# A change to a kernel

A Trainium2 kernel in raw Bass. Each change is traced through the code before it is run; then its result is given, and at the end why.

## The inputs

From the reference program:

~~~python
D_MODEL = 1024
BATCH = 1
SEQ = 512
DEPTH = 1
DEC_BATCH = 1
DEC_SEQ = 1024
PAST_LEN = 128
GRID_W = 64
N_Q_HEADS = 8
N_KV_HEADS = 2
GQA_GROUP = N_Q_HEADS // N_KV_HEADS
HEAD_DIM = 64
ATTN_WIDTH = N_Q_HEADS * HEAD_DIM
KV_WIDTH = N_KV_HEADS * HEAD_DIM
ROPE_THETA = 10000.0
Q_BLOCK = 128
M_HEADS = 4
M_HEAD_DIM = 128
M_WIDTH = M_HEADS * M_HEAD_DIM
M_CHUNK = 64
N_GATE_PRE = 4 * M_HEADS
D_FF = 2816
CONV_W = 3
EPS = 1e-6
IN_SIZES = (ATTN_WIDTH, KV_WIDTH, KV_WIDTH,
            M_WIDTH, M_WIDTH, M_WIDTH, M_WIDTH,
            N_GATE_PRE,
            D_MODEL, D_MODEL)
D_IN = ATTN_WIDTH + 2 * KV_WIDTH + 4 * M_WIDTH + N_GATE_PRE + 2 * D_MODEL
kernel_name = "hybrid_axial_gqa_mlstm_convffn_encoder"
_drawn_inputs = setup_inputs
def setup_inputs(seed: int = 0) -> dict:
    key = jax.random.key(seed)
    ks = jax.random.split(key, 24)
    f32 = jnp.float32
    def w(k, shape, fan_in):
        return jax.random.normal(k, shape, f32) * (fan_in ** -0.5)
    def gain(k, shape):
        return 1.0 + 0.05 * jax.random.normal(k, shape, f32)
    kb = jax.random.split(ks[17], 4)
    fbias = jnp.linspace(3.0, 6.0, M_HEADS, dtype=f32)
    b_if = jnp.concatenate([
        0.1 * jax.random.normal(kb[0], (M_HEADS,), f32),
        fbias + 0.1 * jax.random.normal(kb[1], (M_HEADS,), f32),
        0.1 * jax.random.normal(kb[2], (M_HEADS,), f32),
        fbias + 0.1 * jax.random.normal(kb[3], (M_HEADS,), f32)])
    b_if = jnp.tile(b_if[None], (DEPTH, 1))
    return {
        "x_prompt": jax.random.normal(ks[0], (BATCH, SEQ, D_MODEL), f32),
        "x_sample": jax.random.normal(ks[1], (DEC_BATCH, DEC_SEQ, D_MODEL), f32),
        "norm_mix_pre": gain(ks[2], (DEPTH, D_MODEL)),
        "w_in": w(ks[3], (DEPTH, D_MODEL, D_IN), D_MODEL),
        "b_if": b_if,
        "q_norm": gain(ks[4], (DEPTH, HEAD_DIM)),
        "k_norm": gain(ks[5], (DEPTH, HEAD_DIM)),
        "mlstm_norm": gain(ks[6], (DEPTH, M_WIDTH)),
        "w_attn_o": w(ks[7], (DEPTH, ATTN_WIDTH, D_MODEL), ATTN_WIDTH),
        "w_mlstm_o": w(ks[8], (DEPTH, M_WIDTH, D_MODEL), M_WIDTH),
        "w_out": w(ks[9], (DEPTH, D_MODEL, D_MODEL), D_MODEL),
        "norm_mix_post": gain(ks[10], (DEPTH, D_MODEL)),
        "norm_ffn_pre": gain(ks[11], (DEPTH, D_MODEL)),
        "w_up": w(ks[12], (DEPTH, D_MODEL, 2 * D_FF), D_MODEL),
        "conv_w": w(ks[13], (DEPTH, CONV_W, D_FF), CONV_W),
        "conv_b": 0.01 * jax.random.normal(ks[14], (DEPTH, D_FF), f32),
        "w_down": w(ks[15], (DEPTH, D_FF, D_MODEL), D_FF),
        "norm_ffn_post": gain(ks[16], (DEPTH, D_MODEL)),
    }
def setup_inputs(seed=0):
    import zlib
    import numpy as np
    out = dict(_drawn_inputs(seed))
    spreads = {}
    factors = {'q_norm': 8.0, 'k_norm': 8.0, 'conv_b': 8.0, 'mlstm_norm': 2.683}
    for name, (base, spread) in spreads.items():
        noise = np.random.default_rng([zlib.crc32(name.encode()), seed]).standard_normal(out[name].shape)
        drawn = base * np.exp(spread * noise) if base else spread * noise
        out[name] = __import__('jax').numpy.asarray(drawn.astype(out[name].dtype))
    for name, factor in factors.items():
        out[name] = (out[name] * factor).astype(out[name].dtype)
    return out
~~~

## The kernel

This version passes the check below. Parts that the changes do not touch are left out, as marked.

~~~python
from contextlib import ExitStack
import concourse.bass as bass
from concourse import mybir
F32 = mybir.dt.float32
F32R = mybir.dt.float32r
ACT = mybir.ActivationFunctionType
ALU = mybir.AluOpType
AX_X = mybir.AxisListType.X
P = 128
D = 1024
KD = D // P
SEG_TILES = (4, 8)
NT = sum(SEG_TILES)
TOK = NT * P
CH = 512
NCH = TOK // CH
# ... lines 17 to 22 left out
MH, MD = 4, 128
MW = MH * MD
# ... lines 25 to 31 left out
N_GATE = 4 * MH
COL_GA = COL_GATE + N_GATE
Q_SCALE = HEAD ** -0.5
NEG = -1.0e30
SEG_OF_CHUNK = [(0, 4), (4, 12), (4, 12)]
A_GROUPS = 4
def ring(i, c):
    return 2 * i + c, c % 2, i + c // 2
def mm3(pe, out, w_hi, w_lo, x_hi, x_lo, first, last, **kw):
    pe.matmul(out, w_hi, x_hi, start=first, stop=False, **kw)
    pe.matmul(out, w_lo, x_hi, start=False, stop=False, **kw)
    return pe.matmul(out, w_hi, x_lo, start=False, stop=last, **kw)
def norm_and_qkv(nc, k):
    with ExitStack() as ctx:
        def sb(name, shape, dt=F32):
            return ctx.enter_context(nc.sbuf_tensor(name, shape, dt))
        used = []
        def sem(name):
            used.append(ctx.enter_context(nc.semaphore(name)))
            return used[-1]
        fill = k.fill
        WQ = QKV + N_GATE
        wq_hi = sb("wqkv_hi", [P, KD, WQ], F32R)
        wq_lo = sb("wqkv_lo", [P, KD, WQ], F32R)
        raw = sb("wqkv_raw", [P, 4, WQ])
        gain = sb("mix_gain", [P, D])
        qk_gain = sb("qk_gain", [P, NHEADS_QK, HEAD])
        head_gain = sb("head_gain", [P, 2, HEAD])
        cos = sb("cos", [P, NT, HEAD // 2])
# ... lines 61 to 68 stand in the diff
        qk_n = sb("qk_n", [P, NHEADS_QK, HEAD])
        rot_a = sb("rot_a", [P, NHEADS_QK, HEAD // 2])
        rot_b = sb("rot_b", [P, NHEADS_QK, HEAD // 2])
        qk_r = sb("qk_r", [P, NHEADS_QK, HEAD])
        qkT_hi, qkT_lo = (sb(f"qkT_{s}", [P, 2, QK // P, P], F32R) for s in ("hi", "lo"))
        stat = sb("stat", [P, 8])
        qstat = sb("qstat", [P, 4, NHEADS_QK])
        pT2 = ctx.enter_context(nc.psum_tensor("pT", [P, 2, CH], F32))
        pT = pT2[:, :, :].rearrange("p b (a t) -> p (b a) t", t=P)
        fill.pZ = pT2
        pQ = ctx.enter_context(nc.psum_tensor("pQ", [P, 2, D], F32))
        pR = ctx.enter_context(nc.psum_tensor("pR", [P, KD, P], F32))
        gain_in, const_in = sem("mix_gain_in"), sem("const_in")
        w_in = [sem(f"qkv_w_in{b}") for b in range(4)]
        w_hi_done, w_split = sem("qkv_w_hi_done"), sem("qkv_w_split")
        x_in = [sem(f"x_in{b}") for b in range(2)]
        squared, rooted, rs_ready = sem("squared"), sem("rooted"), sem("rs_ready")
        x_scaled, x_turned = sem("x_scaled_s"), sem("x_turned")
        h_hi_done, h_lo_done = sem("h_hi_done"), sem("h_lo_done")
        h_out, v_out, qkT_out = ([sem(f"{n}{b}") for b in range(2)] for n in ("h_out", "v_out", "qkT_out"))
        qkv_done, qk_squared, qk_summed = sem("qkv_done"), sem("qk_squared"), sem("qk_summed")
        qk_rooted, qk_rs, qk_normed = sem("qk_rooted"), sem("qk_rs"), sem("qk_normed")
        v_copied, v_split, gates_placed = sem("v_copied"), sem("v_split_a"), sem("gates_placed")
        qk_gained, half_a, qk_rot = sem("qk_gained"), sem("half_a"), sem("qk_rot")
        qk_turned, qkT_copied, qkT_split = sem("qk_turned"), sem("qkT_copied"), sem("qkT_split")
        gates_kept, gates_zero = sem("gates_kept"), sem("gates_zero")
# ... lines 95 to 97 left out
        tile_of_h = [x.rearrange("(a p) t -> p a t", p=P) for x in (k.h_hi, k.h_lo)]
# ... lines 99 to 101 left out
        def h_tile(t):
            if t < CH // P:
                return fill.h_hi[:, 0:KD, cols(t)], fill.h_lo[:, 0:KD, cols(t)]
            return h_hi[t % 2][:, :, :], h_lo[t % 2][:, :, :]
# ... lines 106 to 164 left out
        def _(act):
# ... lines 166 to 181 left out
            def qk_stats(t):
# ... lines 183 to 195 left out
                act.activation(g_pad[:, b, :].rearrange("p (a d n) -> p d a n", a=2, d=2)[:, :, :, 0:MH],
# ... lines 197 to 210 left out
            act.dma_start(gain[:, :], k.norm_mix_pre.partition_broadcast(P)).then_inc(gain_in, 16)
# ... lines 212 to 241 left out
        def _(dve):
# ... lines 243 to 246 left out
            def scale(t):
# ... lines 248 to 253 left out
                dve.scalar_tensor_tensor(out=xs[:, b, :], in0=x_t[:, b, :], scalar=stat[:, 4 + b:5 + b],
                                         in1=gain[:, :], op0=ALU.mult, op1=ALU.mult).then_inc(x_scaled, 1)
# ... lines 256 to 259 left out
            def qk_norm(t):
# ... lines 261 to 272 left out
                dve.tensor_tensor(qk_n[:, :, :], pQ[:, b, 0:QK].rearrange("p (h d) -> p h d", d=HEAD),
                                  qstat[:, 2, :].unsqueeze(2).to_broadcast([P, NHEADS_QK, HEAD]),
                                  ALU.mult).then_inc(qk_normed, 1)
                dve.wait_ge(qk_normed, t + 1)
                dve.tensor_tensor(qk_n[:, :, :], qk_n[:, :, :], qk_gain[:, :, :], ALU.mult).then_inc(qk_gained, 1)
# ... lines 278 to 283 left out
            dve.wait_ge(gain_in, 16)
# ... lines 285 to 296 left out
            for h0, h1, g, factor in ((0, NQ, 0, Q_SCALE), (NQ, NHEADS_QK, 1, 1.0)):
                dve.tensor_scalar(qk_gain[:, h0:h1, :], head_gain[:, g:g + 1, :].to_broadcast([P, h1 - h0, HEAD]),
                                  factor, None, ALU.mult).then_inc(gain_scaled, 1)
# ... lines 300 to 316 left out
        def _(pool):
            pool.wait_ge(const_in, 64)
            for t in range(NT):
# ... lines 320 to 326 left out
                pool.tensor_tensor(rot_a[:, :, :], x0, c_row, ALU.mult).then_inc(half_a, 1)
                pool.tensor_tensor(rot_b[:, :, :], x1, s_row, ALU.mult).then_inc(half_a, 1)
# ... lines 329 to 334 left out
                pool.tensor_tensor(rot_a[:, :, :], x0, s_row, ALU.mult).then_inc(half_a, 1)
                pool.tensor_tensor(rot_b[:, :, :], x1, c_row, ALU.mult).then_inc(rot_free, 1)
# ... lines 337 to 366 left out
                pe.wait_ge(qk_rot, 2 * t + 2)
                pe.wait_ge(gates_placed, t + 1)
                if t:
                    pe.wait_ge(qkT_split, t)
                    pe.wait_ge(gates_kept, t)
                for a in range(QK // P):
                    pe.transpose(pR[:, a, :], qk_r[:, 2 * a:2 * a + 2, :].rearrange("p h d -> p (h d)"),
                                 k.ident[:, :])
                pe.transpose(pR[:, QK // P, :], g_pad[:, t % 2, :], k.ident[:, :]).then_inc(qk_turned, 1)
            turn_x(0)
            turn_x(1)
            project(0)
            for t in range(NT):
                if t + 2 < NT:
                    turn_x(t + 2)
                if t == NT - 1:
                    fill.run(pe, KD)
                    turn_qk(t - 1)
                else:
                    project(t + 1, t - 1 if t else None)
            fill.run(pe, KD)
            turn_qk(NT - 1)
            fill.run(pe, KD * A_GROUPS - fill.begun)
    return used
def units_by_slot(n, slots, front=0):
    out = [(i + 1) * (n - front) // slots - i * (n - front) // slots for i in range(slots)]
# ... lines 393 to 399 stand in the diff
        def sem(name):
            return ctx.enter_context(nc.semaphore(name))
        self.k, self.slots, self.pZ, self.begun, self.asked = k, self.SLOTS, None, 0, self.KEPT
# ... lines 403 to 415 stand in the diff
            out.append(list(range(done // KD, (done + n) // KD)))
            done += n
        return out
    def place(self, g):
        cc, i = divmod(g, self.PASS)
        return cc, cc // NCH * self.PASS + i
    def frees(self, j):
        cc, kt = divmod(j - self.slots, KD)
        return KD * ((cc + 1) * self.PASS - 1) + kt
    def load_w(self, sp, g):
        if g >= self.groups:
            return
        _, tile = self.place(g)
        col = COL_GA + (tile - 4 * MH) * P if tile >= 4 * MH else COL_M + tile * P
        if g >= 2:
            sp.wait_ge(self.split, g - 1)
        sp.dma_start(self.raw[:, g % 2], self.k.w_in.rearrange("(t p) n -> p t n", p=P)[:, :, col:col + P])\
          .then_inc(self.w_in[g % 2], 16)
    def load_h(self, sp, j):
        cc, kt = divmod(j, KD)
        c, s = cc % NCH, j % self.slots
        if j >= self.slots:
            c0, kt0 = divmod(j - self.slots, KD)
            if kt0 == KD - 1:
# ... lines 440 to 447 stand in the diff
            self.asked += 1
    def store(self, sp, g):
        cc, tile = self.place(g)
        c = cc % NCH
        sp.wait_ge(self.kept, g + 1)
        sp.dma_start(self.k.zT[tile * P:(tile + 1) * P, c * CH:(c + 1) * CH], self.z_st[:, g % self.OUT, :])\
          .then_inc(self.z_out[g % self.OUT], 16)
    def wait_stores(self, sp, groups):
        for b in range(self.OUT):
            sp.wait_ge(self.z_out[b], 16 * len(range(b, groups, self.OUT)))
    def high(self, act, g):
        if g >= self.groups:
            return
        act.wait_ge(self.w_in[g % 2], 16 * (g // 2 + 1))
        if g >= 2:
            act.wait_ge(self.product, g - 1)
        act.activation(self.w_hi[:, g % 2], self.raw[:, g % 2], ACT.Copy).then_inc(self.hi_done, 1)
    def low(self, dve, g):
        if g >= self.groups:
            return
        dve.wait_ge(self.hi_done, g + 1)
        dve.tensor_tensor(self.w_lo[:, g % 2], self.raw[:, g % 2], self.w_hi[:, g % 2].bitcast(F32),
                          ALU.subtract).then_inc(self.split, 1)
    def keep(self, act, g):
        act.wait_ge(self.product, g + 1)
        if g >= self.OUT:
            act.wait_ge(self.z_out[g % self.OUT], 16 * (g // self.OUT))
        act.activation(self.z_st[:, g % self.OUT, :], self.pZ[:, g % 2, :], ACT.Copy).then_inc(self.kept, 1)
    def unit(self, pe, x):
        g, kt = divmod(x, KD)
        cc, i = divmod(g, self.PASS)
        b, j = g % 2, KD * cc + kt
        s = j % self.slots
        if kt == 0:
            pe.wait_ge(self.split, g + 1)
            if g >= 2:
                pe.wait_ge(self.kept, g - 1)
# ... lines 485 to 491 stand in the diff
            done.then_inc(self.h_free, 1)
    def run(self, pe, n):
        for x in range(self.begun, self.begun + n):
            self.unit(pe, x)
        self.begun += n
def attention(nc, k):
    with ExitStack() as ctx:
        def sb(name, shape, dt=F32):
            return ctx.enter_context(nc.sbuf_tensor(name, shape, dt))
        used = []
        def sem(name):
            used.append(ctx.enter_context(nc.semaphore(name)))
            return used[-1]
        H2 = HEAD
        fill = k.fill
        fill.pZ = ctx.enter_context(nc.psum_tensor("pZ_a", [P, 2, CH], F32))
        UNITS = [(g, c, NQ // NKV * g + j) for g in range(NKV) for c in range(NCH) for j in range(NQ // NKV)]
        KT = [SEG_OF_CHUNK[c][1] - SEG_OF_CHUNK[c][0] for _, c, _ in UNITS]
        STEPS = [(u, s) for u in range(len(UNITS)) for s in range(KT[u] // 2)]
        NU, NS = len(UNITS), len(STEPS)
        FIRST = [STEPS.index((u, 0)) for u in range(NU)] + [NS]
        LEAD = 4
        PIECES = [[] for _ in range(NS + LEAD)]
        BEGUN = [0]
        for u in range(NU):
            at = range(FIRST[u - 1] - 3, FIRST[u] - 3) if u else range(-LEAD, -LEAD + 1)
# ... lines 518 to 522 left out
        DUE = units_by_slot(fill.groups // 2 * KD - START, NS + LEAD, front=6)
        ENDS = fill.ends(START, DUE + [sum(LAST_PART)])
        q_st, q_m = sb("q_stack", [P, 3, CH], F32R), sb("q_max", [P, 3, CH], F32R)
        k_st, k_m = sb("k_stack", [P, TOK], F32R), sb("k_low", [P, TOK], F32R)
# ... lines 527 to 536 left out
        gi, gf, t0, t1 = (sb(f"gate_{n}", [R, TOK]) for n in ("gi", "gf", "t0", "t1"))
# ... lines 538 to 559 left out
        def slots():
# ... lines 561 to 586 left out
        def _(sp):
            def load_q(u):
# ... lines 589 to 593 left out
                for dst, src in ((q_st[0:H2, b, :], k.qk_hi), (q_st[H2:P, b, :], k.qk_lo), (q_m[0:H2, b, :], k.qk_hi)):
                    sp.dma_start(dst.bitcast(F32), src[h * H2:(h + 1) * H2, cols]).then_inc(q_in[b], 16)
            def load_k(g, s):
                cols = slice(0, CH) if s == 0 else slice(CH, TOK)
                rows = slice((NQ + g) * H2, (NQ + g + 1) * H2)
                for dst, src in ((k_st[0:H2, cols], k.qk_hi), (k_st[H2:P, cols], k.qk_hi), (k_m[0:H2, cols], k.qk_lo)):
                    sp.dma_start(dst.bitcast(F32), src[rows, cols]).then_inc(kv_in[s], 16)
# ... lines 601 to 618 left out
            for q, g, dst in ((0, 0, bias_i), (0, 1, bias_f), (1, 2, bias_i), (1, 3, bias_f)):
                sp.dma_start(dst[32 * q:32 * q + MH, :],
                             k.b_if[g * MH:(g + 1) * MH].rearrange("(p a) -> p a", a=1)).then_inc(bias_in, 16)
            seg1, half_way = FIRST[NQ // NKV], FIRST[NU // 2]
            for i in slots():
# ... lines 624 to 626 left out
                if i == seg1:
                    sp.wait_ge(scored, 2 * seg1)
                    load_k(1, 0)
                    sp.wait_ge(weighed, seg1)
                    load_v(1, 0)
                if i == half_way - 1:
                    sp.wait_ge(scored, 2 * half_way)
                    load_k(1, 1)
                if i == half_way:
                    sp.wait_ge(weighed, half_way)
                    load_v(1, 1)
                for u in ending(i - 3):
                    store_a(u)
                for g in ended_before(i):
                    fill.load_w(sp, g + 4)
                    fill.store(sp, g)
                fill.load_ready(sp, START + sum(DUE[:i + LEAD]))
                if i == SCANS_FROM + 2 * 12:
                    sp.wait_ge(g_dve, 11)
                    for d in range(2):
                        sp.dma_start(k.negA[d * MH:(d + 1) * MH, :], gf[32 * d:32 * d + MH, :]).then_inc(scans_out, 16)
            for g in ended_before(NS):
                fill.load_w(sp, g + 4)
                fill.store(sp, g)
            fill.load_ready(sp, START + sum(DUE))
            store_a(NU - 1)
# ... lines 653 to 659 stand in the diff
        @block.gpsimd
        def _(pool):
            pool.memset(k_m[H2:H2 + 1, :].bitcast(F32), -1.0).then_inc(fixed, 1)
            pool.wait_ge(fixed, 1)
            pool.memset(ones[:, :], 1.0).then_inc(fixed, 1)
            pool.wait_ge(fixed, 2)
            for i, (u, s) in enumerate(STEPS):
                pool.wait_ge(exped, 2 * (i + 1))
                if s == 0:
                    if u >= 2:
                        pool.wait_ge(summed, u - 1)
                    pool.tensor_copy(acc[:, u % 2, :], probs[:, i % 2, :]).then_inc(added_up, 1)
                else:
                    pool.wait_ge(added_up, i)
                    pool.tensor_tensor(acc[:, u % 2, :], acc[:, u % 2, :], probs[:, i % 2, :], ALU.add).then_inc(added_up, 1)
        @block.scalar
        def _(act):
            def exp(i):
                if i >= 2:
                    act.wait_ge(lo_done, i - 1)
                    act.wait_ge(added_up, i - 1)
                for a in range(2):
                    act.wait_ge(scored, 2 * i + a + 1)
                    act.activation(probs[:, i % 2, a * CH:(a + 1) * CH], pS[:, a, :], ACT.Exp).then_inc(exped, 1)
            def keep_hi(i):
                act.wait_ge(exped, 2 * (i + 1))
# ... lines 686 to 712 left out
            for i in slots():
# ... lines 714 to 729 left out
            for bank, n0, n1 in halves:
                for d in range(2):
                    act.activation(k.floor[:, d, n0:n1, :],
                                   gate_banks[1][bank][:, 0:(n1 - n0) * R].rearrange("p (t r) -> p t r", r=R)[:, :, 32 * d:32 * d + MH],
# ... lines 734 to 736 left out
        def _(dve):
# ... lines 738 to 765 left out
            def invert(u):
# ... lines 767 to 771 left out
                dve.tensor_tensor(rwide[:, :, :], wide_ones, rinv[:, :].unsqueeze(2).to_broadcast([P, 4, P]),
                                  ALU.mult).then_inc(widened, 1)
            def normalise(u):
# ... lines 775 to 778 left out
                dve.tensor_tensor(o_out[:, u % 2, :], o_sum[:, u % 2, :], pD[0:H2, :], ALU.mult).then_inc(normed, 1)
            def scan(out_t, data1, op1, n):
                s0, s1 = ((0, SEG_TILES[0] * P), (SEG_TILES[0] * P, TOK))[n // 2]
                if n % 2 == 0:
                    dve.tensor_tensor_scan(out_t[0:32, s0:s1], g_ones[0:32, 0:s1 - s0], data1[0:32, s0:s1], 0.0,
                                           ALU.mult, op1).then_inc(g_dve, 1)
                else:
                    rev = slice(s1 - 1, s0 - 1 if s0 else None, -1)
                    dve.tensor_tensor_scan(out_t[32:64, rev], g_ones[32:64, 0:s1 - s0], data1[32:64, rev], 0.0,
                                           ALU.mult, op1).then_inc(g_dve, 1)
            def gate_scans(n):
# ... lines 790 to 802 left out
                elif n == 10:
                    dve.wait_ge(g_dve, 10)
                    dve.tensor_scalar(gf[:, :], t0[:, :], -1.0, None, ALU.mult).then_inc(g_dve, 1)
# ... lines 806 to 808 left out
            for dst in (bias_i, bias_f):
                dve.memset(dst[:, :], 0.0).then_inc(bias_zero, 1)
# ... lines 811 to 813 left out
            for i in slots():
# ... lines 815 to 837 left out
            for bank, n0, n1 in halves:
                for d in range(2):
                    last = dve.tensor_copy(k.a_col[:, d, n0:n1, :],
                                           gate_banks[0][bank][:, 0:(n1 - n0) * R].rearrange("p (t r) -> p t r", r=R)[:, :, 32 * d:32 * d + MH])
# ... lines 842 to 844 left out
        def _(pe):
# ... lines 846 to 911 left out
            for i in slots():
# ... lines 913 to 927 left out
                    turn_inverse(u)
                half_done = len(PIECES[i + LEAD]) // 2
                for u, p in PIECES[i + LEAD][:half_done]:
                    piece(u, p)
                project(due // 3)
                for u, p in PIECES[i + LEAD][half_done:]:
                    piece(u, p)
            project(LAST_PART[0])
            sums(NU - 1)
            project(LAST_PART[1])
            turn_inverse(NU - 1)
            project(LAST_PART[2])
            pe.wait_ge(exped, 2 * NS)
            pe.wait_ge(g_dve, 12)
            turn_gates(gi, gate_banks[0])
            turn_gates(t0, gate_banks[1])
    return used
def mlstm(nc, k):
    with ExitStack() as ctx:
        def sb(name, shape, dt=F32):
            return ctx.enter_context(nc.sbuf_tensor(name, shape, dt))
        used = []
        def sem(name):
            used.append(ctx.enter_context(nc.semaphore(name)))
            return used[-1]
        fill = k.fill
        fill.pZ = ctx.enter_context(nc.psum_tensor("pZ_m", [P, 2, CH], F32))
        RING, MRING = 3, 4
        raw = sb("m_raw", [P, 2, 3, CH])
        negA = sb("negA_rows", [P, 2, TOK])
        negA_m = sb("negA_masked", [P, MRING, P])
        k.m_T = sb("m_T", [P, MH, TOK])
        q_hi, q_lo = sb("mq_hi", [P, TOK], F32R), sb("mq_lo", [P, TOK], F32R)
        k_hi, k_lo = sb("mk_hi", [P, TOK], F32R), sb("mk_lo", [P, TOK], F32R)
        v_hi, v_lo = sb("mv_hi", [P, NT, MD], F32R), sb("mv_lo", [P, NT, MD], F32R)
        ones = sb("m_ones", [P, 2])
        w_all = sb("w_all", [P, RING, CH])
        w_hi, w_lo = sb("mw_hi", [P, RING, CH], F32R), sb("mw_lo", [P, RING, CH], F32R)
        w_sum = sb("w_sum", [P, 2, 2, CH])
        num = sb("h_num", [P, 2, CH])
        floor_c = sb("floor_c", [P, 4, 2, 4])
        part = sb("h_part", [P, 2, 4, MD])
        a_head = sb("a_head", [P, 2, NT])
        h_c, ss, rs = sb("h_chunk", [P, 4, MD]), sb("n_squares", [P, 4]), sb("n_rs", [P, 4])
        power, guarded = sb("n_power", [P, 4]), sem("n_guarded")
        gain, half_gain = sb("m_gain", [P, MH]), sb("m_half_gain", [P, MH])
        o_t = sb("o_gate", [P, CH])
        pS = ctx.enter_context(nc.psum_tensor("pMS", [P, 2, CH], F32))
        pN = ctx.enter_context(nc.psum_tensor("pMN", [P, 2, CH], F32))
        pV = ctx.enter_context(nc.psum_tensor("pMV", [P, 2, 4, MD], F32))
        fixed, masked = sem("m_fixed"), sem("masked")
        raw_in, neg_in = [sem(f"m_raw_in{b}") for b in range(2)], [sem(f"neg_in{c}") for c in range(NCH)]
        hi_qk, split, a_ready = sem("m_hi"), sem("m_split"), sem("a_ready")
        v_turned, v_hi_done, v_split = sem("v_turned"), sem("v_hi_done"), sem("v_split")
        scored, decayed, multiplied = sem("m_scored"), sem("decayed"), sem("multiplied")
        hi_done, lo_done, weighed = sem("w_hi_done"), sem("w_lo_done"), sem("m_weighed")
        cleared, added_up = sem("w_sum_cleared"), sem("w_sum_added")
        den_done, den_read = sem("den_done"), sem("den_read")
        copied_f, copied_b, steps = sem("copied_f"), sem("copied_b"), sem("m_steps")
        h_turned, scaled, added = sem("h_turned"), sem("m_scaled"), sem("m_added")
        squared, rooted, n_scaled, n_turned, gated = (sem("n_squared"), sem("n_rooted"), sem("n_scaled"),
                                                      sem("n_turned"), sem("n_gated"))
        gain_in, gain_half, o_in, o_ready, gate_ready = (sem("m_gain_in"), sem("m_gain_half"), sem("o_in"),
                                                         sem("o_ready"), sem("o_gate_ready"))
        block = ctx.enter_context(nc.Block())
        STEPS = [(c, i) for c in range(NCH) for i in range(*SEG_OF_CHUNK[c])]
        ONE = []
        for s, (c, i) in enumerate(STEPS):
            r = i - 4 * c
            if r <= 3:
                ONE.append((s, 0, max(r, 0), 4, r if r >= 0 else None))
            if r >= 0:
                ONE.append((s, 1, 0, min(r, 3) + 1, r if r <= 3 else None))
        NS, NI = len(STEPS), len(ONE)
        LAST = [max(m for m, x in enumerate(ONE) if STEPS[x[0]][0] == c) for c in range(NCH)]
        ITEMS = [(n, m) for n in range(MH) for m in range(NI)]
        FIRST = [n * NI + min(m for m, x in enumerate(ONE) if x[0] == s) for n in range(MH) for s in range(NS)]
# ... lines 1005 to 1008 left out
        TAIL = GATE
# ... lines 1010 to 1013 left out
        SLOTS = len(ITEMS) + TAIL
        DUE = units_by_slot(fill.groups * KD - START - 2 * TAIL, len(ITEMS), front=18) + [2] * TAIL
# ... lines 1016 to 1025 left out
        def after(x, lag):
            return [j for j in range(NCH * MH) if last_of(j) + lag == x]
        def made_ready(x):
            n, m = divmod(x, NI)
            if m in PREPARE:
                j = NCH * n + PREPARE[m] + (NCH if PREPARE[m] == 0 else 0)
                return [j] if j < NCH * MH else []
            return []
        zrow = k.zT.rearrange("(a p) t -> a p t", p=P)
        @block.sync
        def _(sp):
            def load_qkv(j):
                n, c = divmod(j, NCH)
                if j >= 2:
                    sp.wait_ge(split, 2 * (j - 1))
                    sp.wait_ge(v_turned, j - 1)
                for x, a in enumerate((n, MH + n, 2 * MH + n)):
                    sp.dma_start(raw[:, j % 2, x, :], zrow[a, :, cut(c)]).then_inc(raw_in[j % 2], 16)
            def load_neg(j):
                n, c = divmod(j, NCH)
                if n:
                    sp.wait_ge(decayed, last_of(j - NCH) + 1)
                    sp.wait_ge(masked, sum(1 for x in DIAG if x <= last_of(j - NCH)))
                for d in range(2):
                    sp.dma_start(negA[:, d, cut(c)], k.negA[d * MH + n, cut(c)].partition_broadcast(P))\
                      .then_inc(neg_in[c], 16)
            def load_o(j):
                n, c = divmod(j, NCH)
# ... lines 1054 to 1064 stand in the diff
                  .then_inc(gain_in, 16)
            fill.load_ready(sp, START)
            for x in range(SLOTS):
                if x == NI:
                    sp.dma_start(k.early_a[:, :, :], k.aT.rearrange("(a p) t -> p a t", p=P)[:, :, cut(0)])\
                      .then_inc(k.early_in, 16)
                    for w, part in ((k.w_attn_o, 0), (k.w_mlstm_o, 1)):
                        sp.dma_start(k.early_wb[:, part * (MW // P):(part + 1) * (MW // P), :],
                                     w.rearrange("(t p) n -> p t n", p=P)[:, :, 0:P]).then_inc(k.early_in, 16)
                for j in after(x, 0):
                    load_o(j)
                for j in made_ready(x):
                    if 3 <= j + 2 < NCH * MH:
                        load_qkv(j + 2)
                for j in after(x, 1):
                    if j + NCH < NCH * MH:
                        load_neg(j + NCH)
                for g in ENDS[x - 1] if x else ():
                    fill.load_w(sp, g + 4)
                    fill.store(sp, g)
                fill.load_ready(sp, START + sum(DUE[:x]))
            for g in ENDS[-1]:
                fill.store(sp, g)
            fill.wait_stores(sp, fill.groups)
        @block.gpsimd
        def _(pool):
            pool.memset(ones[:, :], 1.0).then_inc(fixed, 1)
            pool.memset(power[:, :], -0.5).then_inc(fixed, 1)
            def mask(y):
# ... lines 1094 to 1099 left out
                if y >= MRING:
                    pool.wait_ge(decayed, DIAG[y - MRING] + 1)
                pool.tensor_tensor(negA_m[:, y % MRING, :], negA[:, d, t0:t0 + P], k.mask[:, d, :],
# ... lines 1103 to 1118 left out
            def gate(j):
                n = j // NCH
                pool.wait_ge(o_ready, j + 1)
                pool.wait_ge(gain_half, 1)
                pool.tensor_scalar(o_t[:, :], o_t[:, :], 1.0, half_gain[:, n:n + 1], ALU.add,
                                   ALU.mult).then_inc(gate_ready, 1)
            asked = 0
            for x in range(SLOTS):
# ... lines 1127 to 1131 left out
                for j in after(x, ROOT):
# ... lines 1133 to 1135 left out
                    pool.tensor_scalar(ss[:, :], ss[:, :], MD * EPS, None, ALU.add).then_inc(guarded, 1)
                    pool.wait_ge(guarded, j + 1)
                    pool.tensor_tensor(rs[:, :], ss[:, :], power[:, :], ALU.pow).then_inc(rooted, 1)
# ... lines 1139 to 1141 left out
        def _(act):
            def prepare(j):
# ... lines 1144 to 1148 left out
                act.activation(k_hi[:, cut(c)], raw[:, b, 1, :], ACT.Copy, scale=MD ** -0.5).then_inc(hi_qk, 1)
# ... lines 1150 to 1152 left out
            def decays(x):
# ... lines 1154 to 1163 left out
                if diag is not None:
                    y = DIAG.index(x)
                    act.wait_ge(masked, y + 1)
                    last = act.activation(w_all[:, x % RING, diag * P:(diag + 1) * P], negA_m[:, y % MRING, :],
# ... lines 1168 to 1185 left out
            def squares(j):
                act.wait_ge(added, j + 1)
                for b in range(4):
                    act.activation(part[:, 1, b, :], h_c[:, b, :], ACT.Square, accum_out=ss[:, b:b + 1]).then_inc(squared, 1)
# ... lines 1190 to 1193 left out
            for x in range(SLOTS):
# ... lines 1195 to 1210 left out
        def _(dve):
            def prepare(j):
# ... lines 1213 to 1217 left out
                dve.tensor_scalar(a_head[:, :, tiles], k.a_col[:, :, tiles, n], 1.0, None, ALU.mult).then_inc(a_ready, 1)
                dve.wait_ge(hi_qk, 2 * (j + 1))
                dve.scalar_tensor_tensor(out=k_lo[:, cut(c)], in0=raw[:, b, 1, :], scalar=MD ** -0.5,
                                         in1=k_hi[:, cut(c)].bitcast(F32), op0=ALU.mult,
# ... lines 1222 to 1227 left out
            def multiply(x):
# ... lines 1229 to 1233 left out
                dve.tensor_tensor(w_all[:, x % RING, cols], w_all[:, x % RING, cols],
                                  pS[:, (NS * n + s) % 2, cols], ALU.mult).then_inc(multiplied, 1)
# ... lines 1236 to 1246 left out
            def denominators(j):
# ... lines 1248 to 1253 left out
                dve.scalar_tensor_tensor(out=floor_c[:, 0, :, :], in0=den, scalar=-1.0, in1=den,
                                         op0=ALU.mult, op1=ALU.max).then_inc(steps, 1)
                dve.wait_ge(steps, 3 * j + 1)
                dve.tensor_tensor(floor_c[:, 1, :, :], floor_c[:, 0, :, :], k.floor[:, :, 4 * c:4 * c + 4, n],
                                  ALU.max).then_inc(steps, 1)
                dve.wait_ge(steps, 3 * j + 2)
                dve.reciprocal(floor_c[:, 2, :, :], floor_c[:, 1, :, :]).then_inc(steps, 1)
            def divide(j):
                n, c = divmod(j, NCH)
                dve.wait_ge(steps, 3 * j + 3)
                dve.wait_ge(h_turned, j + 1)
                if j:
                    dve.wait_ge(added, j)
                    dve.wait_ge(n_turned, j)
                for d in range(2):
                    dve.tensor_tensor(part[:, d, :, :], pV[:, d, :, :],
                                      floor_c[:, 2, d, :].unsqueeze(2).to_broadcast([P, 4, MD]),
                                      ALU.mult).then_inc(scaled, 1)
                dve.wait_ge(scaled, 2 * j + 2)
                dve.tensor_tensor(h_c[:, :, :], part[:, 0, :, :], part[:, 1, :, :],
                                  ALU.add).then_inc(added, 1)
            def norm(j):
                dve.wait_ge(rooted, j + 1)
                dve.tensor_tensor(part[:, 0, :, :], h_c[:, :, :], rs[:, :].unsqueeze(2).to_broadcast([P, 4, MD]),
                                  ALU.mult).then_inc(n_scaled, 1)
            def gate(j):
                n, c = divmod(j, NCH)
                dve.wait_ge(n_turned, j + 1)
                dve.wait_ge(gate_ready, j + 1)
                dve.tensor_tensor(k.m_T[:, n, cut(c)], pV[:, 1, :, :].rearrange("p b d -> p (b d)"), o_t[:, :],
# ... lines 1284 to 1292 stand in the diff
                    keep_lo(x)
                for j in after(x, DIVIDE):
                    divide(j)
                if x < len(ITEMS):
                    for j in made_ready(x):
                        prepare(j)
                if x:
                    for g in ENDS[x - 1]:
                        fill.low(dve, g + 2)
                for j in after(x, NORM):
                    norm(j)
                for j in after(x, GATE):
                    gate(j)
                for j in after(x, SUMS):
                    keep_num(j)
                for j in after(x, DENOMINATOR):
                    denominators(j)
            dve.wait_ge(gated, NCH * MH)
        @block.tensor
        def _(pe):
            def project(n):
                fill.run(pe, n)
            def prepare(j):
                n, c = divmod(j, NCH)
                b = j % 2
                pe.wait_ge(raw_in[b], 48 * (j // 2 + 1))
                if j:
                    pe.wait_ge(v_split, j)
                divided = sum(1 for y in range(NCH * MH) if last_of(y) + TURN <= ready_at[j])
# ... lines 1322 to 1386 left out
            for x in range(SLOTS):
# ... lines 1388 to 1392 left out
                else:
# ... lines 1394 to 1398 left out
                    if FIRST[t] == x and t + 2 < NS * MH:
# ... lines 1400 to 1407 left out
def late_half(nc, k):
    with ExitStack() as ctx:
# ... lines 1410 to 1412 left out
        TH, RING, XR = TOK // 2, 4, 4
# ... lines 1414 to 1416 left out
            def sb(name, shape, dt=F32):
                return stack.enter_context(nc.sbuf_tensor(name, shape, dt))
            return sb
        with ExitStack() as tokens:
# ... lines 1421 to 1423 left out
            U_hi, U_lo = (sb(f"branch_{s}_f32", [P, KD, TOK]) for s in ("hi", "lo"))
# ... lines 1425 to 1432 left out
        with ExitStack() as tokens:
# ... lines 1434 to 1436 left out
            X_hi, X_lo = (sb(f"branch_{s}", [P, KD, TOK], F32R) for s in ("hi", "lo"))
            with ExitStack() as first:
                sb = allocate(first)
                wo_hi0, wo_lo0 = sb("wo_hi0", [P, KD, CH], F32R), sb("wo_lo0", [P, KD, CH], F32R)
                x_t = sb("xr_t", [P, 2, D])
                o_raw = sb("o_raw", [P, 2, D])
                with ExitStack() as only_merge:
                    sb = allocate(only_merge)
                    sig = sb("sig", [P, 2, 2, TOK])
# ... lines 1446 to 1448 left out
                    m_st = sb("m_st", [P, 2, TOK])
# ... lines 1450 to 1465 left out
        sb = allocate(ctx)
        sb("under_tokens", [P, 3 * D])
        down_all = sb("wd_all", [P, 2, KD * TOK // D, D])
# ... lines 1469 to 1489 left out
        mT_hi_done, mT_split = sem("mT_hi_done"), sem("mT_split")
        wo_in, wo_hi_done, wo_split = [sem(f"wo_in{b}") for b in range(4)], sem("wo_hi_done"), sem("wo_split")
        gain_in, m_in, x_in = sem("o_gain_in"), [sem(f"o_raw_in{b}") for b in range(2)], [sem(f"xr_in{b}") for b in range(2)]
# ... lines 1493 to 1604 left out
        def x_row(n):
            which, c = CHUNKS[n] if n < NP else (1, KD * TOK // D - 2)
# ... lines 1607 to 1620 left out
        def _(sp):
# ... lines 1622 to 1627 left out
            def load_sig(f):
                if f >= 2:
                    sp.wait_ge(mixed, 2 * NCH * (f - 1))
                for g in range(2):
                    sp.dma_start(sig[:, f % 2, g, :], zv[4 * MH + g * KD + f, :, :]).then_inc(sig_in[f % 2], 16)
# ... lines 1633 to 1671 left out
            for g, dst in ((k.norm_mix_post, post), (k.norm_ffn_pre, pre)):
                sp.dma_start(dst[:, :], g.partition_broadcast(P)).then_inc(gain_in, 16)
# ... lines 1674 to 1903 left out
        def _(act):
# ... lines 1905 to 1933 left out
            def m_hi(c, rows):
                act.activation(X_hi[:, KB + rows.start:KB + rows.stop, cut(c)], k.m_T[:, rows, cut(c)],
# ... lines 1936 to 2099 left out
        def _(dve):
# ... lines 2101 to 2115 left out
            def mix(f, c):
# ... lines 2117 to 2123 left out
                dve.tensor_tensor(m_st[:, f % 2, cut(c)], merged(at, 0), sig[:, f % 2, 0, cut(c)],
                                  ALU.mult).then_inc(mixed, 1)
                dve.tensor_tensor(gated[:, at % 2, :], merged(at, 1), sig[:, f % 2, 1, cut(c)],
                                  ALU.mult).then_inc(mixed, 1)
# ... lines 2128 to 2144 left out
            def post_norm(t):
# ... lines 2146 to 2148 left out
                dve.scalar_tensor_tensor(out=pN[:, :], in0=pY[:, t % 2, :], scalar=stat[:, 2:3], in1=post[:, :],
                                         op0=ALU.mult, op1=ALU.mult).then_inc(normed, 1)
# ... lines 2151 to 2158 left out
                dve.scalar_tensor_tensor(out=row[:, :], in0=x_t[:, t % 2, :], scalar=stat[:, 5:6], in1=pre[:, :],
                                         op0=ALU.mult, op1=ALU.mult).then_inc(h_scaled, 1)
# ... lines 2161 to 2164 left out
            def m_lo(c, rows, made):
                dve.wait_ge(mT_hi_done, made)
                at = slice(KB + rows.start, KB + rows.stop)
                dve.tensor_tensor(X_lo[:, at, cut(c)], k.m_T[:, rows, cut(c)], X_hi[:, at, cut(c)].bitcast(F32),
# ... lines 2169 to 2199 left out
            dve.wait_ge(gain_in, 32)
# ... lines 2201 to 2218 left out
            def convolve(f, c, done, first):
                for w in range(CONV_W):
                    tap, x = taps[:, w, f:f + 1], gate[:, c * CH + w:c * CH + w + CH]
                    b = f % 2 if done is one_conv else c
                    if w == 0:
                        dve.tensor_scalar(conv[:, b, :], x, tap, None, ALU.mult).then_inc(done, 1)
                    else:
                        dve.wait_ge(done, first + w)
                        dve.scalar_tensor_tensor(out=conv[:, b, :], in0=x, scalar=tap, in1=conv[:, b, :], op0=ALU.mult,
                                                 op1=ALU.add).then_inc(done, 1)
            def one_multiply(f):
# ... lines 2230 to 2233 left out
                dve.tensor_tensor(acts[:, f % 2, :], gelu[:, f % 2, :], pF[:, 2 * (f % 2) + 1, :], ALU.mult).then_inc(one_act, 1)
# ... lines 2235 to 2273 left out
            def pair_multiply(f):
                dve.wait_ge(val1, f + 1)
                for c in range(2):
# ... lines 2277 to 2279 left out
                    dve.tensor_tensor(act_of(f, c), act_of(f, c), gelu[:, c, :], ALU.mult).then_inc(pair_act, 1)
# ... lines 2281 to 2343 left out
            def invert(n):
# ... lines 2345 to 2348 left out
                dve.scalar_tensor_tensor(out=y, in0=y, scalar=f_stat[:, 2, n:n + 1], in1=f_gain, op0=ALU.mult,
                                         op1=ALU.mult).then_inc(scaled, 1)
# ... lines 2351 to 2355 left out
            def first_gain(t):
                dve.wait_ge(half_squared, t + 1)
                y = y_sum[:, UPPER[t], 0:CH]
                dve.tensor_tensor(y, y, f_gain[:, 0:CH], ALU.mult).then_inc(half_gained, 1)
            def finish_upper(t):
# ... lines 2361 to 2367 left out
                rs = f_stat[:, 1, n:n + 1]
                dve.scalar_tensor_tensor(out=y1, in0=y1, scalar=rs, in1=f_gain[:, CH:D], op0=ALU.mult,
                                         op1=ALU.mult).then_inc(scaled, 1)
                dve.scalar_tensor_tensor(out=y0, in0=y0, scalar=rs, in1=x_row(n)[:, 0:CH], op0=ALU.mult,
# ... lines 2372 to 2552 left out
def encoder_block(nc, x, norm_mix_pre, w_in, b_if, q_norm, k_norm, mlstm_norm_w, w_attn_o, w_mlstm_o, w_out,
# ... lines 2554 to 2561 left out
    k.v_hi, k.v_lo = (scratch(f"v_{s}_scratch", (TOK, NKV * HEAD)) for s in ("hi", "lo"))
    k.qk_hi, k.qk_lo = (scratch(f"qkT_{s}_scratch", (QK, TOK)) for s in ("hi", "lo"))
    k.h_hi, k.h_lo = (scratch(f"hT_{s}_scratch", (D, TOK)) for s in ("hi", "lo"))
    k.aT = scratch("aT_scratch", (MW, TOK))
    k.zT = scratch("zT_scratch", (4 * MW + 2 * D, TOK))
    k.negA = scratch("negA_scratch", (2 * MH, TOK))
    k.acts = scratch("acts_scratch", (7, NFF // 2, P, TOK // 2))
    k.mergedT, k.x1 = scratch("mergedT_scratch", (D, TOK)), scratch("x1_scratch", (TOK, D))
    with ExitStack() as ctx:
        def sb(stack, name, shape, dt=F32):
            return stack.enter_context(nc.sbuf_tensor(name, shape, dt))
# ... lines 2573 to 2577 left out
        with ExitStack() as mix:
            k.early_a, k.early_wb = sb(mix, "early_a", [P, MW // P, CH]), sb(mix, "early_wb", [P, 2 * MW // P, P])
            k.a_col = sb(mix, "a_col", [P, 2, NT, MH])
            k.floor = sb(mix, "floor", [P, 2, NT, MH])
            k.fill = Projection(nc, mix, k)
            with ExitStack() as proj:
                k.gates = sb(proj, "gates", [P, TOK])
# ... lines 2585 to 2599 left out
def kernel(**inputs):
# ... lines 2601 to 2614 left out
    args.append(nc.dram_tensor("out_y", (TOK, D), F32, kind="ExternalOutput").ap())
# ... lines 2616 to 2619 left out
~~~

## The check

Each version is built for the chip and then run in the instruction-level simulator with its race detector on. The run must end, and the outputs must be finite and agree with the reference within bounds. A version can fail by a data race, a semaphore race, a deadlock, NaN or inf, wrong values, a read of memory that it has not written, or a refusal by the build. The simulator fills memory that was never written with NaN and refuses most reads of bytes that still belong to an earlier tile.

## Change 1, to the kernel above

~~~diff
--- before.py
+++ after.py
@@ -61,8 +61,8 @@
         sin = sb("sin", [P, NT, HEAD // 2])
         x_t = sb("x_t", [P, 2, D])
         xs = sb("x_scaled", [P, 2, D])
-        h_hi = [sb(f"h_hi{b}", [P, KD, P], F32R) for b in range(2)]
-        h_lo = [sb(f"h_lo{b}", [P, KD, P], F32R) for b in range(2)]
+        h_hi, h_lo = ([a[:, 2 * b:2 * b + 2, :].rearrange("p a (k t) -> p (a k) t", t=P) for b in range(2)]
+                      for a in (fill.more_hi, fill.more_lo))
         qk_sq = sb("qk_sq", [P, NHEADS_QK, HEAD])
         v_hi, v_lo = sb("v_st_hi", [P, 2, NKV * HEAD], F32R), sb("v_st_lo", [P, 2, NKV * HEAD], F32R)
         g_pad = sb("gate_cols", [P, 2, P])
@@ -393,7 +393,7 @@
     out[0] += front
     return out
 class Projection:
-    RAW, OUT, SLOTS, PASS = 2, 4, 10, 16
+    RAW, OUT, SLOTS, PASS = 2, 4, 12, 16
     def __init__(self, nc, ctx, k):
         def sb(name, shape, dt=F32):
             return ctx.enter_context(nc.sbuf_tensor(name, shape, dt))
@@ -403,13 +403,19 @@
         self.groups = 2 * NCH * self.PASS
         self.raw = sb("win_raw", [P, 2, KD, P])
         self.w_hi, self.w_lo = sb("win_hi", [P, 2, KD, P], F32R), sb("win_lo", [P, 2, KD, P], F32R)
-        self.h_hi, self.h_lo = sb("hT_hi", [P, self.slots, CH], F32R), sb("hT_lo", [P, self.slots, CH], F32R)
+        self.h_hi, self.h_lo = sb("hT_hi", [P, KD, CH], F32R), sb("hT_lo", [P, KD, CH], F32R)
+        more = self.slots - KD
+        self.more_hi, self.more_lo = sb("hT_more_hi", [P, more, CH], F32R), sb("hT_more_lo", [P, more, CH], F32R)
         self.z_st = sb("z_st", [P, self.OUT, CH])
         self.w_in, self.z_out = [sem(f"win_in{b}") for b in range(2)], [sem(f"z_out{b}") for b in range(self.OUT)]
         self.h_in = [sem(f"hT_in{b}") for b in range(self.slots)]
         self.hi_done, self.split = sem("win_hi_done"), sem("win_split")
         self.product, self.kept, self.h_free = sem("z_product"), sem("z_kept"), sem("hT_free")
     KEPT = KD
+    def h_slot(self, s):
+        if s < KD:
+            return self.h_hi[:, s, :], self.h_lo[:, s, :]
+        return self.more_hi[:, s - KD, :], self.more_lo[:, s - KD, :]
     def ends(self, start, units):
         out, done = [], start
         for n in units:
@@ -440,8 +446,8 @@
                 sp.wait_ge(self.product, (c0 + 1) * self.PASS)
             else:
                 sp.wait_ge(self.h_free, (KD - 1) * c0 + kt0 + 1)
-        for x, dst in ((self.k.h_hi, self.h_hi), (self.k.h_lo, self.h_lo)):
-            sp.dma_start(dst[:, s, :].bitcast(F32), x[kt * P:(kt + 1) * P, c * CH:(c + 1) * CH]).then_inc(self.h_in[s], 16)
+        for x, dst in zip((self.k.h_hi, self.k.h_lo), self.h_slot(s)):
+            sp.dma_start(dst.bitcast(F32), x[kt * P:(kt + 1) * P, c * CH:(c + 1) * CH]).then_inc(self.h_in[s], 16)
     def load_ready(self, sp, done):
         while self.asked < 2 * NCH * KD and (self.asked < self.slots or self.frees(self.asked) < done):
             self.load_h(sp, self.asked)
@@ -485,7 +491,7 @@
         if i == 0 and j >= self.KEPT:
             pe.wait_ge(self.h_in[s], 32 * (j // self.slots + (0 if s < self.KEPT else 1)))
         done = mm3(pe, self.pZ[:, b, :], self.w_hi[:, b, kt, :], self.w_lo[:, b, kt, :],
-                   self.h_hi[:, s, :], self.h_lo[:, s, :], kt == 0, kt == KD - 1)
+                   *self.h_slot(s), kt == 0, kt == KD - 1)
         if kt == KD - 1:
             done.then_inc(self.product, 1)
         elif i == self.PASS - 1:
@@ -653,7 +659,6 @@
             for g in ENDS[-1]:
                 fill.load_w(sp, g + 4)
                 fill.store(sp, g)
-            fill.wait_stores(sp, fill.groups // 2)
             for b in range(2):
                 sp.wait_ge(a_out[b], 16 * (NU // 2))
             sp.wait_ge(scans_out, 32)
@@ -1054,11 +1059,13 @@
                 if j:
                     sp.wait_ge(gated, j)
                 sp.dma_start(o_t[:, :], zrow[3 * MH + n, :, cut(c)]).then_inc(o_in, 16)
+            fill.wait_stores(sp, 2 * fill.PASS)
             load_qkv(0)
             load_neg(0)
             load_qkv(1)
             load_neg(1)
             load_neg(2)
+            fill.wait_stores(sp, fill.groups // 2)
             load_qkv(2)
             for n in range(MH):
                 sp.dma_start(gain[:, n:n + 1], k.mlstm_norm[n * MD:(n + 1) * MD].rearrange("(p a) -> p a", a=1))\
@@ -1284,9 +1291,10 @@
                                   ALU.mult).then_inc(gated, 1)
             prepare(0)
             multiply(0)
-            dve.wait_ge(gain_in, 16 * MH)
-            dve.tensor_scalar(half_gain[:, :], gain[:, :], 0.5 * MD ** 0.5, None, ALU.mult).then_inc(gain_half, 1)
             for x in range(SLOTS):
+                if x == 2:
+                    dve.wait_ge(gain_in, 16 * MH)
+                    dve.tensor_scalar(half_gain[:, :], gain[:, :], 0.5 * MD ** 0.5, None, ALU.mult).then_inc(gain_half, 1)
                 if x + 1 < len(ITEMS):
                     multiply(x + 1)
                 if x < len(ITEMS):
~~~

### Trace

1. The hunks, in order.
- Norm: `h_hi`, `h_lo` stop being four `sb` tensors and become views of `fill.more_hi` and `fill.more_lo`.
- `SLOTS` goes from 10 to 12, so `self.slots` and the `h_in` list grow.
- `Projection`: `hT_hi/lo` becomes `[P, KD, CH]`, plus `hT_more_hi/lo` of `[P, 4, CH]`; new `h_slot`.
- `load_h`: destinations come from `h_slot(s)`.
- `unit`: the `mm3` operands come from `*self.h_slot(s)`.
- Attention sync: `fill.wait_stores(sp, fill.groups // 2)` is removed.
- mLSTM sync: `wait_stores(sp, 2 * fill.PASS)` goes before `load_qkv(0)`, and `wait_stores(sp, fill.groups // 2)` before `load_qkv(2)`.
- mLSTM vector: the `gain_in` wait and the `half_gain` write move to x == 2.

2. Shape of the views. `a[:, 2*b:2*b+2, :]` is `[P, 2, 512]`. Splitting 512 into k=4, t=128 and merging (a k) gives strides 512 and 128. Since 4*128 = 512, the merge is one step of 128 with count 8. The result is `[P, 8, 128]` in F32R, the old shape and dtype. b=0 covers slots 8 and 9, b=1 slots 10 and 11, so the buffers are disjoint. Partitions stay in dim 0, which is what the Trainium skill's SBUF page requires of an operand. `h_tile(t)` for t < 4 uses `fill.h_hi[:, 0:KD, cols(t)]`, whose `0:KD` now spans all of the tensor's slots.

3. Does norm's own projection touch slots 8 to 11 while they hold h tiles? The fill in norm ends with `fill.run(pe, KD * A_GROUPS - fill.begun)`, which is units 0 to 31, groups 0 to 3. All have cc = 0, so j = 0..7 and s = 0..7, all served by `self.h_hi`. No fill matmul meets the views.

4. Could a fill load enter slots 8 to 11 while norm still uses them? j = 8..11 passes `self.asked < self.slots` with no wait in `load_h`, so the first `load_ready` call issues four unguarded loads. The printed calls are in attention and mLSTM. Norm's sync lines (106 to 164), the start of attention's (601 to 618) and the code between phases (2585 to 2599) are left out. Slots 8 to 11 are not needed until unit 128, far past norm's 32, so nothing printed needs a load in norm. Across phases, attention's own SBUF tensors already reuse freed norm memory, so the phase boundary must finish norm's matmul reads and h_out reads. This is a residual risk, not a finding.

5. Load counts with 12 slots. `unit` waits 32*(j//12 + (0 if s<8 else 1)).
- j=8: s=8, waits 32, first load of slot 8.
- j=12: s=0, waits 32; slot 0's first contents were written in norm, so this is its first load.
- j=20: s=8, waits 64, second load.
- j=47: s=11, waits 32*(3+1)=128; slot 11 is loaded at j=11, 23, 35, 47, four times.

Each load is two DMAs of 16, so the counts match. A slot is reloaded only after its previous use, which itself waited for the full earlier count, so two generations are never in flight together.

6. Slot release. For j=12, `divmod(0, 8)` gives c0=0, kt0=0 and a wait of `h_free` ≥ 1; `frees` = 8*15+0 = 120, the last unit reading slot 0. For j=19, kt0=7 and the wait is `product` ≥ 16, group 15's last matmul. For j=20, c0=1, kt0=0, `h_free` ≥ 8: seven increments from cc=0 plus the first of cc=1. For j=47, j-12=35 gives c0=4, kt0=3, `h_free` ≥ 32, which is 28+4. Can the earlier requests deadlock? The condition `self.frees(self.asked) < done` compares with the same unit stream; the waits are the same sequence, attached to a j two larger. Sync meets each at the point where it met it before. No cycle arises.

7. The removed store wait. zT is written by `store(g)`: cc=0 is chunk 0 with g=0..15, cc=1 is g=16..31, cc=2 is g=32..47. `load_qkv(0)` reads tiles 0, 4, 8 of chunk 0; `load_qkv(1)` the same tiles of chunk 1. Both lie within g < 32, and `wait_stores(32)` waits 16*8 = 128 on each `z_out[b]`. `load_qkv(2)` reads chunk 2, groups 32, 36 and 40, behind the wait for 16*12 = 192. `load_o`, the other zT read printed in this phase, is first called in the later loop on the same queue.

8. Can `z_out[b]` reach 128 with mixed partial increments? The Trainium skill's DMA page warns that two DMAs in flight on one semaphore can do that. `keep(g)` waits `z_out[g % OUT] >= 16 * (g // OUT)` before writing `z_st`, and `store` waits `kept >= g + 1`. So store g+4 is issued only after store g has counted fully, one in flight per semaphore. 128 therefore means eight whole stores.

9. What else relied on the removed wait? `z_st` belongs to `Projection`, outside attention's tensors, so stores still in flight lose no memory. The next writer, `keep(50)`, waits `z_out[2]` ≥ 192. `a_out` and `scans_out` remain waited for before negA and aT are read. `z_out` is made by `Projection`, not collected in attention's `used`. The attention stores depend only on `kept`, so both new waits end.

10. Moved `half_gain`. Sync issues the gain loads after `load_qkv(2)`, which waits `split` ≥ 2 and `v_turned` ≥ 1. `split` comes from vector's `prepare(0)`, before x=0, and `v_turned` from the tensor engine's first preparation. Vector reaches x=2 after two trips; its wait for 64 depends on nothing behind it. If `prepare(1)` or `prepare(2)` falls in x < 2, its raw data is issued before the gains. Pool's `gate` reads `half_gain` only after `gain_half` ≥ 1, at the `ROOT` lag after a finished chunk. The write has no same-engine reader next to it.

11. Space in mLSTM, with growth of 8192 bytes. The phase's tensors: 12288 raw + 12288 negA + 2048 + 24576 m_T + 36864 q/k/v + 6144 + 12288 + 8192 + 4096 + 4096 + 2048 + 2048 + about 312 = 127288. Mix: 8192+4096+768, plus fill 8192+16384+49152+8192, is 94976. The sum is 222264, above the usual figure of about 208 KiB, but that figure cannot bind: the passing norm phase used 50176+12544+4096+2560+512+3072+16384+16384+2560+2048+1024+7680+10240+192 = 129472, plus mix 86784 and gates 6144, 222400 in all. Norm falls to 214208. Attention grows by 8192, but its tensors are partly left out, so its total cannot be formed.

12. Operands: `more_hi` is F32R with 512 columns, contiguous, so `mm3` keeps its one-bank output; `dst.bitcast(F32)` acts on the same kind of slice. Both names are set in `Projection` before norm reads them.

13. Weighing: no fault follows from the printed lines. The riskiest new access is the first load into slots 8 to 11 over norm's h tiles, closed as far as printed by `load_ready` being called only in later phases. The split store wait is closed by `keep`'s `z_out` wait. Attention's space is the other unseen part. The forecast is a pass.

Verdict before the run: it passes the check (chance of passing: 80 in 100).

### Result

The version failed with a data race.

~~~text
RaceCondition: Single-core race (core 0)
READ(m_T) without proper synchronization with prior op WRITE(xr_t) that updates a_in1 to 16, but this READ only waited on a_in1 >= 0 since its last clear or decrement (12 increments before that are not counted). The prior op is SDMA packets on HWDGE queue of SP (qSPDynamicHW) engines 0,1,2,3,4,5,6,7,8,9,10,11,12,13,14,15 (#577 on engine 0).
Prior Instruction I-14436 :  SP DMACopy out=[dt.float32@xr_t_set:[[2048, 128], [512, 4], [1, 512]]] in=[dt.float32@aT_scratch_set+512:[[1536, 128], [196608, 4], [1, 512]]] queue=qSPDynamicHW mode=Copy oob_is_err=True cce_op=AluOpType.bypass single_packet=False ant_dge_precooked=True  update:S[a_in1]+=16
Current Instruction I-15968 : ACT Activation out=[dt.float32r@branch_hi_set+6656:[[12288, 128], [1536, 4], [1, 512]]] in=[dt.float32@m_T_set+512:[[6144, 128], [1536, 4], [1, 512]], 0, 1, 0] func=ActivationFunctionType.Copy  update:S[mT_hi_done]++1
~~~

## Trying a fix

The ACT copy into `branch_hi` reads `m_T`, chunk 1, where the SP load of `aT_scratch` into `xr_t` (`a_in1` += 16) wrote, waiting only for `a_in1` >= 0. They are different tensors, so they now share bytes: `late_half` reads `k.m_T` after mlstm's stack has closed and has placed its own tensors. Two more slots, each of high and low 2048 bytes, enlarge the surrounding `Projection` by 8192 and push `m_T` up by that, likely its tail under `xr_t`. `SLOTS` = 12 set it off. `m_T` stood 26624 bytes into mlstm's tensors (12288 + 12288 + 2048) and must stand at 18432: `raw` 12288 plus `w_all` 6144. Reordering restores its address exactly; a wait would only order the load after the read, leaving other overlaps with `m_T` unsettled.

~~~diff
--- before.py
+++ after.py
@@ -960,12 +960,12 @@
         RING, MRING = 3, 4
         raw = sb("m_raw", [P, 2, 3, CH])
+        w_all = sb("w_all", [P, RING, CH])
+        k.m_T = sb("m_T", [P, MH, TOK])
         negA = sb("negA_rows", [P, 2, TOK])
         negA_m = sb("negA_masked", [P, MRING, P])
-        k.m_T = sb("m_T", [P, MH, TOK])
         q_hi, q_lo = sb("mq_hi", [P, TOK], F32R), sb("mq_lo", [P, TOK], F32R)
         k_hi, k_lo = sb("mk_hi", [P, TOK], F32R), sb("mk_lo", [P, TOK], F32R)
         v_hi, v_lo = sb("mv_hi", [P, NT, MD], F32R), sb("mv_lo", [P, NT, MD], F32R)
         ones = sb("m_ones", [P, 2])
-        w_all = sb("w_all", [P, RING, CH])
         w_hi, w_lo = sb("mw_hi", [P, RING, CH], F32R), sb("mw_lo", [P, RING, CH], F32R)
         w_sum = sb("w_sum", [P, 2, 2, CH])
~~~

The 8192 bytes added below mlstm are taken back in front of `m_T`, so it returns to the address that passed beside every tensor of `late_half`. The other moved tensors belong to mlstm alone and its total stays the same. This rests on placement in program order. What remains is a later fault that the stopped run hid, or another left-out tensor that `late_half` takes from a shifted address; `early_a` and `early_wb` come before `Projection` and did not move. Chance of passing: 88 in 100.

The patched version passed the check.

The run confirms that the patch clears the reported race without exposing another; the patched version was not run on a chip. It cures the fault and gives up no slot, view or moved wait. "must stand at 18432" is too strong: by the layout, partly guessed from left-out lines, nearby offsets clear `xr_t` too. `m_T` still depends on placement; allocating it in a stack that outlives `late_half`'s reads would end that, space permitting.

## Why change 1 failed

The deciding rule comes from the code: a tensor read after its stack has closed keeps its bytes only while no later tensor that is written before the read lies over them. The message shows no wait that orders the load into `xr_t` against the read, so before the change only placement kept `m_T` safe from that load. A chip can be harmed as well: where `aT` bytes land first they replace `m_T` values, and a wait on that load before the read would merely fix the wrong data.

The trace in hindsight. Step 11 went wrong: "Space in mLSTM, with growth of 8192 bytes". It asked only whether the phase fits, assuming that nothing depends on where a tensor lies.

The printed code showed otherwise: `k.m_T = sb("m_T", ...)` sits in `mlstm`'s stack, while `m_hi` and `m_lo` in `late_half` read `k.m_T`. Such a tensor has to be placed against the next phase's layout. `under_tokens`, `down_all`, `X_hi`, `wo_hi0` and `xr_t` suggest that layout, though left-out lines could change it.

Step 9 came near it, noting that `z_st` belongs to `Projection`, but followed only the store buffers. Step 13 then named the loads over norm's views and attention's space as the risks; the patched version keeps both. The slot, wait and `half_gain` steps, 5 to 8 and 10, hold, and that code stands unchanged in the patched version.

To carry over. When a change resizes, adds, removes or reorders tensors on a stack, so that others move, list handles kept on a shared object and read after their stack has closed, then recompute their byte ranges against every tensor the next phase writes before the last such read.
